# Rebalancing the key-product and weight-split work between the vector and GpSimd engines, and normalising the prompt memory keys earlier

A Trainium2 kernel in raw Bass, reviewed for correctness before it was run.

## The reference

~~~python
import jax, jax.numpy as jnp
from jax import lax
import numpy as np
D_MODEL = 1024
BATCH = 1
SEQ = 256
DEPTH = 1
DEC_BATCH = 8
DEC_SEQ = 1
PAST_LEN = 1024
PAGE_SIZE = 128
D_MIX = D_MODEL
HEAD_DIM = 64
POOL_WIDTH = D_MIX // 4
POOL_WINDOWS = (2, 4, 8, 16)
POOL_GROUP = POOL_WIDTH // len(POOL_WINDOWS)
POOL_BUF = max(POOL_WINDOWS) - 1
MOBA_WIDTH = D_MIX // 2
MOBA_HEADS = MOBA_WIDTH // HEAD_DIM
MOBA_BLOCK = 256
MOBA_TOPK = 3
MOBA_Q_CHUNK = 32
MEM_WIDTH = D_MIX - POOL_WIDTH - MOBA_WIDTH
MEM_HEADS = MEM_WIDTH // HEAD_DIM
MEM_LEN = 256
ROT_DIM = HEAD_DIM // 4
ROPE_THETA = 500000.0
D_FF = 2816
RMS_EPS = 1e-6
IN_COLS = POOL_WIDTH + 3 * MOBA_WIDTH + MEM_WIDTH
kernel_name = "hymba_pool_moba_memxattn_macaron_step"
def rmsnorm(x, g):
    xf = x.astype(jnp.float32)
    y = xf * lax.rsqrt(jnp.mean(xf * xf, axis=-1, keepdims=True) + RMS_EPS)
    return (y * g.astype(jnp.float32)).astype(x.dtype)
def rotary(x, pos):
    half = ROT_DIM // 2
    inv = jnp.power(jnp.float32(ROPE_THETA), -jnp.arange(half, dtype=jnp.float32) * (2.0 / ROT_DIM))
    ang = pos.astype(jnp.float32)[:, None] * inv[None, :]
    cos = jnp.cos(ang)[None, :, None, :]
    sin = jnp.sin(ang)[None, :, None, :]
    xr = x[..., :ROT_DIM].astype(jnp.float32)
    x1, x2 = xr[..., :half], xr[..., half:]
    rot = jnp.concatenate([x1 * cos - x2 * sin, x2 * cos + x1 * sin], axis=-1).astype(x.dtype)
    return jnp.concatenate([rot, x[..., ROT_DIM:]], axis=-1)
def swiglu_ffn(x, g, w_in, w_out):
    gate, up = jnp.split(rmsnorm(x, g) @ w_in, 2, axis=-1)
    return (jax.nn.silu(gate) * up) @ w_out
def pool_mixer(u, buf, pos, pool_w, pool_scale):
    B, T, C = u.shape
    ext = jnp.concatenate([buf, u], axis=1).astype(jnp.float32)
    cs = jnp.concatenate([jnp.zeros((B, 1, C), jnp.float32), jnp.cumsum(ext, axis=1)], axis=1)
    end = cs[:, POOL_BUF + 1:]
    means = []
    for gi, w in enumerate(POOL_WINDOWS):
        sl = slice(gi * POOL_GROUP, (gi + 1) * POOL_GROUP)
        start = cs[:, POOL_BUF + 1 - w: POOL_BUF + 1 - w + T, sl]
        cnt = jnp.minimum(w, pos + 1).astype(jnp.float32)[None, :, None]
        means.append((end[..., sl] - start) / cnt)
    pooled = (jnp.concatenate(means, axis=-1) - ext[:, POOL_BUF:]).astype(u.dtype)
    pg = pooled.reshape(B, T, len(POOL_WINDOWS), POOL_GROUP)
    y = jnp.einsum("btgc,gcd->btgd", pg, pool_w).reshape(B, T, C) * pool_scale
    new_buf = ext[:, -POOL_BUF:].astype(u.dtype)
    return y, new_buf
def moba_attention(q, k, v, q_pos):
    B, Q, H, Dh = q.shape
    L = k.shape[1]
    nb = max(-(-L // MOBA_BLOCK), MOBA_TOPK)
    pad = nb * MOBA_BLOCK - L
    kb = jnp.pad(k, ((0, 0), (0, pad), (0, 0), (0, 0))).reshape(B, nb, MOBA_BLOCK, H, Dh)
    vb = jnp.pad(v, ((0, 0), (0, pad), (0, 0), (0, 0))).reshape(B, nb, MOBA_BLOCK, H, Dh)
    kmean = jnp.mean(kb.astype(jnp.float32), axis=2)
    qc = min(MOBA_Q_CHUNK, Q)
    n_ch = -(-Q // qc)
    qpad = n_ch * qc - Q
    qs = jnp.pad(q, ((0, 0), (0, qpad), (0, 0), (0, 0))).reshape(B, n_ch, qc, H, Dh).transpose(1, 0, 2, 3, 4)
    ps = jnp.pad(q_pos, (0, qpad), mode="edge").reshape(n_ch, qc)
    bi = jnp.arange(B)[:, None, None]
    hi = jnp.arange(H)[None, :, None]
    blk_pos = jnp.arange(MOBA_BLOCK, dtype=jnp.int32)
    scale = Dh ** -0.5
    def one_chunk(args):
        qch, pch = args
        qf = qch.astype(jnp.float32)
        own = pch // MOBA_BLOCK
        s = jnp.einsum("bqhd,bnhd->bhqn", qf, kmean)
        fully_past = jnp.arange(nb)[None, :] < own[:, None]
        s = jnp.where(fully_past[None, None], s, -jnp.inf)
        top_s, top_i = lax.top_k(s, MOBA_TOPK)
        idx = jnp.concatenate([top_i, jnp.broadcast_to(own[None, None, :, None], (B, H, qc, 1))], axis=-1)
        masks = [jnp.isfinite(top_s[..., i])[..., None] for i in range(MOBA_TOPK)]
        own_pos = own[:, None] * MOBA_BLOCK + blk_pos[None, :]
        masks.append((own_pos <= pch[:, None])[None, None])
        logits = []
        for i in range(MOBA_TOPK + 1):
            ks = kb[bi, idx[..., i], :, hi].astype(jnp.float32)
            lg = jnp.einsum("bqhd,bhqkd->bhqk", qf, ks) * scale
            logits.append(jnp.where(masks[i], lg, -jnp.inf))
        p = jax.nn.softmax(jnp.concatenate(logits, axis=-1), axis=-1)
        p = p.reshape(B, H, qc, MOBA_TOPK + 1, MOBA_BLOCK)
        out = sum(jnp.einsum("bhqk,bhqkd->bqhd", p[:, :, :, i], vb[bi, idx[..., i], :, hi].astype(jnp.float32))
                  for i in range(MOBA_TOPK + 1))
        return out.astype(q.dtype)
    out = lax.map(one_chunk, (qs, ps))
    return out.transpose(1, 0, 2, 3, 4).reshape(B, n_ch * qc, H, Dh)[:, :Q]
def mem_attention(q, mk, mv):
    lg = jnp.einsum("bthd,bmhd->bhtm", q.astype(jnp.float32), mk.astype(jnp.float32)) * (HEAD_DIM ** -0.5)
    p = jax.nn.softmax(lg, axis=-1)
    return jnp.einsum("bhtm,bmhd->bthd", p, mv.astype(jnp.float32)).astype(q.dtype)
def mem_kv(mem, mem_norm, mem_w_kv, mem_k_norm):
    B, M, _ = mem.shape
    mk, mv = jnp.split(rmsnorm(mem, mem_norm) @ mem_w_kv, 2, axis=-1)
    mk = rmsnorm(mk.reshape(B, M, MEM_HEADS, HEAD_DIM), mem_k_norm)
    return mk, mv.reshape(B, M, MEM_HEADS, HEAD_DIM)
def trunk_layer(x, pos, k_past, v_past, pool_buf, mk, mv,
                ffn1_norm, ffn1_w_in, ffn1_w_out, mix_norm, w_in, pool_w, pool_scale,
                q_norm, k_norm, mem_q_norm, w_out, ffn2_norm, ffn2_w_in, ffn2_w_out):
    B, T, _ = x.shape
    x = x + 0.5 * swiglu_ffn(x, ffn1_norm, ffn1_w_in, ffn1_w_out)
    h = rmsnorm(x, mix_norm)
    proj = h @ w_in
    c1 = POOL_WIDTH
    c2 = c1 + MOBA_WIDTH
    c3 = c2 + MOBA_WIDTH
    c4 = c3 + MOBA_WIDTH
    u, q, k, v, qm = proj[..., :c1], proj[..., c1:c2], proj[..., c2:c3], proj[..., c3:c4], proj[..., c4:]
    y_pool, new_buf = pool_mixer(u, pool_buf, pos, pool_w, pool_scale)
    q = rotary(rmsnorm(q.reshape(B, T, MOBA_HEADS, HEAD_DIM), q_norm), pos)
    k = rotary(rmsnorm(k.reshape(B, T, MOBA_HEADS, HEAD_DIM), k_norm), pos)
    v = v.reshape(B, T, MOBA_HEADS, HEAD_DIM)
    k_all = jnp.concatenate([k_past, k], axis=1)
    v_all = jnp.concatenate([v_past, v], axis=1)
    y_moba = moba_attention(q, k_all, v_all, pos).reshape(B, T, MOBA_WIDTH)
    qm = rmsnorm(qm.reshape(B, T, MEM_HEADS, HEAD_DIM), mem_q_norm)
    y_mem = mem_attention(qm, mk, mv).reshape(B, T, MEM_WIDTH)
    x = x + jnp.concatenate([y_pool, y_moba, y_mem], axis=-1) @ w_out
    x = x + 0.5 * swiglu_ffn(x, ffn2_norm, ffn2_w_in, ffn2_w_out)
    return x, k, v, new_buf
def setup_inputs(seed: int = 0) -> dict:
    key = jax.random.key(seed)
    ks = jax.random.split(key, 32)
    n_pages = PAST_LEN // PAGE_SIZE
    n_used = DEC_BATCH * n_pages
    n_phys = n_used + n_used // 4
    f32 = jnp.float32
    def nrm(k, shape, scale=1.0):
        return jax.random.normal(k, shape, f32) * scale
    def gain(k, shape):
        return 1.0 + 0.05 * jax.random.normal(k, shape, f32)
    page_table = jax.random.permutation(ks[8], n_phys)[:n_used].reshape(DEC_BATCH, n_pages).astype(jnp.int32)
    return {
        "x_prompt": nrm(ks[0], (BATCH, SEQ, D_MODEL)),
        "x_sample": nrm(ks[1], (DEC_BATCH, DEC_SEQ, D_MODEL)),
        "mem_prompt": nrm(ks[2], (BATCH, MEM_LEN, D_MODEL)),
        "cache_k": nrm(ks[3], (DEPTH, n_phys, PAGE_SIZE, MOBA_HEADS, HEAD_DIM)),
        "cache_v": nrm(ks[4], (DEPTH, n_phys, PAGE_SIZE, MOBA_HEADS, HEAD_DIM)),
        "cache_mem_k": nrm(ks[5], (DEPTH, DEC_BATCH, MEM_LEN, MEM_HEADS, HEAD_DIM)),
        "cache_mem_v": nrm(ks[6], (DEPTH, DEC_BATCH, MEM_LEN, MEM_HEADS, HEAD_DIM)),
        "state_pool": nrm(ks[7], (DEPTH, DEC_BATCH, POOL_BUF, POOL_WIDTH)),
        "page_table": page_table,
        "ffn1_norm": gain(ks[9], (DEPTH, D_MODEL)),
        "ffn1_w_in": nrm(ks[10], (DEPTH, D_MODEL, 2 * D_FF), D_MODEL ** -0.5),
        "ffn1_w_out": nrm(ks[11], (DEPTH, D_FF, D_MODEL), D_FF ** -0.5),
        "mix_norm": gain(ks[12], (DEPTH, D_MODEL)),
        "w_in": nrm(ks[13], (DEPTH, D_MODEL, IN_COLS), D_MODEL ** -0.5),
        "pool_w": nrm(ks[14], (DEPTH, len(POOL_WINDOWS), POOL_GROUP, POOL_GROUP), POOL_GROUP ** -0.5),
        "pool_scale": 1.0 + 0.1 * jax.random.normal(ks[15], (DEPTH, POOL_WIDTH), f32),
        "q_norm": gain(ks[16], (DEPTH, HEAD_DIM)),
        "k_norm": gain(ks[17], (DEPTH, HEAD_DIM)),
        "mem_norm": gain(ks[18], (DEPTH, D_MODEL)),
        "mem_w_kv": nrm(ks[19], (DEPTH, D_MODEL, 2 * MEM_WIDTH), D_MODEL ** -0.5),
        "mem_q_norm": gain(ks[20], (DEPTH, HEAD_DIM)),
        "mem_k_norm": gain(ks[21], (DEPTH, HEAD_DIM)),
        "w_out": nrm(ks[22], (DEPTH, D_MIX, D_MODEL), D_MIX ** -0.5),
        "ffn2_norm": gain(ks[23], (DEPTH, D_MODEL)),
        "ffn2_w_in": nrm(ks[24], (DEPTH, D_MODEL, 2 * D_FF), D_MODEL ** -0.5),
        "ffn2_w_out": nrm(ks[25], (DEPTH, D_FF, D_MODEL), D_FF ** -0.5),
    }
def reference(x_prompt, x_sample, mem_prompt, cache_k, cache_v, cache_mem_k, cache_mem_v, state_pool, page_table,
              ffn1_norm, ffn1_w_in, ffn1_w_out, mix_norm, w_in, pool_w, pool_scale, q_norm, k_norm,
              mem_norm, mem_w_kv, mem_q_norm, mem_k_norm, w_out, ffn2_norm, ffn2_w_in, ffn2_w_out):
    n_p, t_p, _ = x_prompt.shape
    n_s, t_s, _ = x_sample.shape
    past_len = page_table.shape[1] * PAGE_SIZE
    pos_p = jnp.arange(t_p, dtype=jnp.int32)
    pos_s = past_len + jnp.arange(t_s, dtype=jnp.int32)
    empty_kv = jnp.zeros((n_p, 0, MOBA_HEADS, HEAD_DIM), x_prompt.dtype)
    empty_buf = jnp.zeros((n_p, POOL_BUF, POOL_WIDTH), x_prompt.dtype)
    hp, hs = x_prompt, x_sample
    kp_l, vp_l, mkp_l, mvp_l, bp_l, ks_l, vs_l, bs_l = [], [], [], [], [], [], [], []
    for l in range(DEPTH):
        lw = (ffn1_norm[l], ffn1_w_in[l], ffn1_w_out[l], mix_norm[l], w_in[l], pool_w[l], pool_scale[l],
              q_norm[l], k_norm[l], mem_q_norm[l], w_out[l], ffn2_norm[l], ffn2_w_in[l], ffn2_w_out[l])
        mk_p, mv_p = mem_kv(mem_prompt, mem_norm[l], mem_w_kv[l], mem_k_norm[l])
        hp, kp, vp, bp = trunk_layer(hp, pos_p, empty_kv, empty_kv, empty_buf, mk_p, mv_p, *lw)
        k_past = cache_k[l][page_table].reshape(n_s, past_len, MOBA_HEADS, HEAD_DIM)
        v_past = cache_v[l][page_table].reshape(n_s, past_len, MOBA_HEADS, HEAD_DIM)
        hs, ksn, vsn, bs = trunk_layer(hs, pos_s, k_past, v_past, state_pool[l], cache_mem_k[l], cache_mem_v[l], *lw)
        kp_l.append(kp); vp_l.append(vp); mkp_l.append(mk_p); mvp_l.append(mv_p); bp_l.append(bp)
        ks_l.append(ksn); vs_l.append(vsn); bs_l.append(bs)
    return (hp, hs, jnp.stack(kp_l), jnp.stack(vp_l), jnp.stack(mkp_l), jnp.stack(mvp_l), jnp.stack(bp_l),
            jnp.stack(ks_l), jnp.stack(vs_l), jnp.stack(bs_l))
_drawn_inputs = setup_inputs
def setup_inputs(seed=0):
    import zlib
    import numpy as np
    out = dict(_drawn_inputs(seed))
    spreads = {}
    factors = {'q_norm': 8.0, 'mem_q_norm': 8.0, 'ffn2_norm': 3.218}
    for name, (base, spread) in spreads.items():
        noise = np.random.default_rng([zlib.crc32(name.encode()), seed]).standard_normal(out[name].shape)
        drawn = base * np.exp(spread * noise) if base else spread * noise
        out[name] = __import__('jax').numpy.asarray(drawn.astype(out[name].dtype))
    for name, factor in factors.items():
        out[name] = (out[name] * factor).astype(out[name].dtype)
    return out
~~~

## The kernel before

This version passed the check below.

Parts that the change does not touch are left out, as marked.

~~~python
from contextlib import ExitStack
import concourse.bass as bass
from concourse import mybir
import numpy as np
F32 = mybir.dt.float32
F32R = mybir.dt.float32r
BF16 = mybir.dt.bfloat16
I32 = mybir.dt.int32
ALU = mybir.AluOpType
ACT = mybir.ActivationFunctionType
AX = mybir.AxisListType
ds = bass.ds
P = 128
D = 1024
KT = D // P
DFF = 2816
HT = DFF // P
NS = 8
NP = 256
N = NS + NP
POOL, MOBA, MEM = 256, 512, 256
HD = 64
MH, CH = MOBA // HD, MEM // HD
PAST, PAGE, BLOCK = 1024, 128, 256
PAGES = PAST // PAGE
BLOCKS = PAST // BLOCK
EPS = 1e-6
SCALE = HD ** -0.5
NEG = -1e30
WINDOWS = (2, 4, 8, 16)
BUF = 15
EDGE = 16
ROT, HALF_ROT, THETA = 16, 8, 500000.0
RING = 4
U_MEM = 0
U_FFN1 = U_MEM + 4
U_WIN = U_FFN1 + 3 * HT
U_MIX = U_WIN + 16
U_FFN2 = U_MIX + KT
U_END = U_FFN2 + 3 * HT
LEAD = 2
X_BANKS = (5, 6, 7, 0, 1, 2, 3, 4)
M_ORDER = (4, 5, 6, 7, 0, 1, 2, 3)
J_ORDER = (2, 3, 0, 1)
KV_SLOTS = 4
QB = 3
HELD = 6
KV_STREAM = ([("k", b) for b in range(NS)] + [("mk", 0)] + [("v", b) for b in range(4)] + [("mv", 0)] +
             [("v", b) for b in range(4, NS)])
KV_AT = {kb: n for n, kb in enumerate(KV_STREAM)}
GP_PAGES = 6
def shape_constants():
    c = {}
    c["ident"] = np.eye(P, dtype=np.float32)
    c["causal"] = np.where(np.arange(P)[None, :] <= np.arange(P)[:, None], 0.0, NEG).astype(np.float32)
    inv = np.power(np.float32(THETA), -np.arange(HALF_ROT, dtype=np.float32) * np.float32(2.0 / ROT)).astype(np.float32)
    pos = np.concatenate([np.arange(NP), np.full(P, PAST)]).astype(np.float32).reshape(3, P)
    ang = (pos.T[:, :, None] * inv[None, None, :]).astype(np.float32)
    c["rope"] = np.stack([np.cos(ang), np.sin(ang)], axis=1).astype(np.float32)
    band = np.zeros((P, 2, 4, NP), np.float32)
    samp = np.zeros((P, 4, NS), np.float32)
    for g, w in enumerate(WINDOWS):
        for t in range(NP):
# ... lines 64 to 81 left out
    c["rank"] = np.tile(np.arange(1, BLOCKS + 1, dtype=np.float32), (32, 1))
    return c
def layer(nc, a):
    ctx = ExitStack()
    with ctx:
        cursor = [1152]
        def place(name, shape, dt=F32, at=None):
            size = 4 * int(np.prod(shape[1:]))
            if at is None:
# ... lines 91 to 93 left out
        def sem(name):
            return ctx.enter_context(nc.semaphore(name))
# ... lines 96 to 181 left out
        banks = ctx.enter_context(nc.psum_tensor("banks", [P, 8, 512], F32))
# ... lines 183 to 215 left out
        MID_STORES = 8
# ... lines 217 to 230 left out
        V_ORDER = [0, 1, 2, 3, "mem", 4, 5, 6, 7]
        def raw_level(n, i):
            return 16 * (n // RING + 1) + 16 * i + (16 if n >= U_WIN + 12 else 0)
        Y_GROUPS = ((0, 1), (1, 1), (2, 1), (0, 0), (1, 0), (2, 0))
# ... lines 235 to 243 left out
        Y_BANKS = (4, 5, 6, 7, 0, 1)
        act_engine = [None]
        QUERY_AT = (4, 6, 7, 9, 11, 13)
        TURN_BANKS = (0, 1, 2, 0, 2, 3)
        V_DONE = (4, 5, 9)
        ROWS_DONE = (3, 4, 7)
        PCOLS_DONE = (2, 3, 5)
# ... lines 251 to 271 left out
        def _(sp):
# ... lines 273 to 345 left out
            def load_projection(r):
                j = J_ORDER[r % 4]
                if r < 12:
                    c0 = POOL + MOBA * (r // 4)
                    load_unit(U_WIN, r, 0, w_in[:, 2 * j:2 * j + 2, c0:c0 + 512])
                    return
                sp.wait_ge(lo_ready, U_WIN + r - RING + 1)
                dst = raw[:, (U_WIN + r) % RING, :].rearrange("p (k c) -> p k c", k=2)
                last = POOL + 3 * MOBA
                sp.dma_start(dst[:, :, 0:256], w_in[:, 2 * j:2 * j + 2, 0:256]).then_inc(raw_loaded[(U_WIN + r) % RING], 16)
                sp.dma_start(dst[:, :, 256:512], w_in[:, 2 * j:2 * j + 2, last:last + 256])\
                    .then_inc(raw_loaded[(U_WIN + r) % RING], 16)
            for r in range(13):
                load_projection(r)
# ... lines 360 to 369 left out
            for n in range(7, len(KV_STREAM)):
                load_kv(n)
            sp.wait_ge(nrm_ready, 7)
            sp.wait_ge(proj_evac, 12)
            sp.dma_start(a["k_out"][0, 0].rearrange("(t p) h d -> p t (h d)", p=P), kp[:]).then_inc(mid_stored, 16)
            sp.dma_start(a["v_out"][0, 0].rearrange("(t p) h d -> p t (h d)", p=P), vp[:]).then_inc(mid_stored, 16)
            sp.dma_start(a["mk_out"][0, 0].rearrange("(t p) h d -> p t (h d)", p=P), mem_kv[:, :, 0:256])\
# ... lines 377 to 379 left out
            sp.dma_start(a["buf_out"][0, 0], up[P - BUF:P, 1, 0:POOL]).then_inc(mid_stored, 16)
            sp.dma_start(a["ks_out"][0, :, 0].rearrange("b h d -> b (h d)"), ks[:]).then_inc(mid_stored, 16)
            sp.dma_start(a["vs_out"][0, :, 0].rearrange("b h d -> b (h d)"), vs[:]).then_inc(mid_stored, 16)
            sp.dma_start(a["state_out"][0, :, BUF - 1, :], us[:, 0:POOL]).then_inc(mid_stored, 16)
            for j in range(4, KT):
                load_unit(U_MIX, j, 0, w_mix[:, j:j + 1, :])
            ffn_in_units(1, 0, 11)
            ffn_out_units(1)
            for g, (rows_, half) in enumerate(Y_GROUPS):
                sp.wait_ge(y_ready[g], 1)
                c0 = half * 512
                dst = a["y_sample"][:, 0, c0:c0 + 512] if rows_ == 0 else a["y_prompt"][0, (rows_ - 1) * P:rows_ * P, c0:c0 + 512]
                sp.dma_start(dst, kv[0:dst.shape[0], g // 3, rows_ * 512:(rows_ + 1) * 512]).then_inc(stored, 16)
            sp.wait_ge(mid_stored, 16 * MID_STORES)
            sp.wait_ge(stored, 16 * 7)
        @block.gpsimd
        def _(pool):
            pool.memset(pool_wd[:], 0.0).then_inc(const_set, 1)
            pool.memset(ones[:], 1.0).then_inc(const_set, 1)
            pool.memset(eps_col[:], EPS).then_inc(const_set, 1)
            pool.memset(dummy[:], 1.0).then_inc(const_set, 1)
            def norm_lo(inst, src, hi, lo, cols, order):
                for idx, m in enumerate(order):
                    pool.wait_ge(xhi_ready, KT * inst + idx + 1)
                    pool.tensor_tensor(lo[:, m, :], src[:, m, 0:cols], hi[:, m, :].bitcast(F32), ALU.subtract)\
                        .then_inc(xlo_ready, 1)
            norm_lo(0, m_tmp, m_hi, m_lo, NP, range(KT))
            norm_lo(1, tmp, x_hi, x_lo, N, range(KT))
            norm_lo(2, tmp, x_hi, x_lo, N, M_ORDER)
            for b in range(NS + 4):
                pool.wait_ge(qb_ready, b + 1)
                if b < NS:
                    slot = kv_wait(pool, "k", b)
                    k_rows = kv[:, slot, 0:GP_PAGES * 512].rearrange("p (t c) -> p t c", c=512)
                    pool.tensor_tensor(k_rows, k_rows, qb[:, b % QB, :].unsqueeze(1).to_broadcast([P, GP_PAGES, 512]),
                                       ALU.mult).then_inc(gp_done, 1)
                else:
                    g = b - NS
                    slot = kv_wait(pool, "mk", 0)
                    m_keys = kv[:, slot, g * 1024:(g + 1) * 1024].rearrange("p (b t c) -> p b t c", b=2, t=2)
                    q_two = qb[:, b % QB, :].rearrange("p (b c) -> p b c", b=2).unsqueeze(2).to_broadcast([P, 2, 2, 256])
                    pool.tensor_tensor(m_keys, m_keys, q_two, ALU.mult).then_inc(gp_done, 1)
            norm_lo(3, tmp, x_hi, x_lo, N, M_ORDER)
        @block.scalar
        def _(act):
            def split(n0, j=0, i=0):
                n = n0 + j
                act.wait_ge(raw_loaded[n % RING], raw_level(n, i))
                if not (isinstance(i, int) and n + 4 * i < RING):
                    act.wait_ge(w_used, 4 * i + n - RING + 1)
                act.activation(w_hi[:, n % RING, :], raw[:, n % RING, :], ACT.Copy).then_inc(hi_ready, 1)
            def norm_squares(inst, src, cols, order, ready, base):
                if inst > 1:
                    act.wait_ge(xlo_ready, KT * inst)
                for idx, m in enumerate(order):
                    act.wait_ge(ready, base + idx + 1)
                    act.activation(tmp[:, m, 0:cols], src[:, m, :], ACT.Square).then_inc(sq_ready, 1)
            def norm_root(inst, cols, bk):
                act.wait_ge(ss_ready, inst + 1)
                act.activation(root[:, 0:cols], bank[bk][:, 0:cols], ACT.Sqrt, bias=eps_col[:, 0:1],
                               scale=1.0 / D).then_inc(root_ready, 1)
            def norm_hi(inst, dst, src, cols, order):
                for idx, m in enumerate(order):
                    act.wait_ge(xn_ready, KT * inst + idx + 1)
                    act.activation(dst[:, m, :], src[:, m, 0:cols], ACT.Copy).then_inc(xhi_ready, 1)
            def silu(f, c, s):
# ... lines 446 to 449 left out
            def ffn(f):
# ... lines 451 to 457 left out
                with act.Fori(0, 5) as i:
                    for j in range(4):
                        split(n0 + 2 * HT + LEAD, j, i)
            def turned(groups):
                for g in groups:
                    dst = (qT, qT, kT, kT, qmT, mkT)[g]
                    act.wait_ge(qk_turned, g + 1)
                    half = 2 * (g % 2) if g < 4 else 0
                    act.activation(dst[:, half:half + 2, :].rearrange("p k c -> p (k c)"), bank[TURN_BANKS[g]][:, :],
                                   ACT.Copy).then_inc(qkT_ready, 1)
            def head_sd(inst, nrows, width):
                act.wait_ge(var_ready, inst + 1)
                act.activation(sd_h[0:nrows, 0:width], var_h[0:nrows, 0:width], ACT.Sqrt).then_inc(sd_ready, 1)
            def head_squares(inst, buf):
                if inst:
                    act.wait_ge(var_ready, inst)
                act.activation(sq_h[0:buf.shape[0], 0:buf.shape[1], 0:buf.shape[2]], buf, ACT.Square).then_inc(sqh_ready, 1)
            def evac(nb_, tts=range(3)):
                for tt in tts:
                    if tt < 2:
                        act.wait_ge(proj_done, 2 * nb_ + tt + 1)
                    else:
                        act.wait_ge(w_used, U_WIN + 4 * nb_ + 4)
                    src = bank[3 * (nb_ % 2) + tt]
                    if tt == 0:
                        act.activation((qs, ks, vs, us)[nb_][:], src[0:NS, :], ACT.Copy).then_inc(proj_evac, 1)
                    else:
                        act.activation((qp, kp, vp, up)[nb_][:, tt - 1, :], src[:, :], ACT.Copy).then_inc(proj_evac, 1)
            def queries(b):
                act.wait_ge(qb_psum, b + 1)
                if b >= QB:
                    act.wait_ge(k_used, b - QB + 1)
                act.activation(qb[:, b % QB, :], bank[6][:, :], ACT.Copy).then_inc(qb_ready, 1)
            act_engine[0] = act
            act.wait_ge(const_set, 4)
# ... lines 493 to 497 left out
            for k in range(KT):
                act.wait_ge(memT_ready, k // 2 + 1)
                act.activation(m_tmp[:, k, :], memT[:, k, :], ACT.Square).then_inc(sq_ready, 1)
            split(0)
            norm_squares(1, xT, N, range(KT), res_ready, 0)
            norm_root(0, NP, 6)
            norm_hi(0, m_hi, m_tmp, NP, range(KT))
            split(1)
            split(2)
            norm_root(1, N, 7)
            norm_hi(1, x_hi, tmp, N, range(KT))
            split(3)
            split(4)
            split(5)
            ffn(0)
            table(ACT.Sqrt, 1)
            for r in range(3):
                split(U_WIN + r)
            norm_squares(2, xT, N, M_ORDER, res_ready, KT)
            norm_root(2, N, 4)
            norm_hi(2, x_hi, tmp, N, M_ORDER)
            split(U_WIN + 3)
            evac(0, [0])
            act.wait_ge(proj_evac, 1)
            head_squares(0, qs[:].unsqueeze(1))
            split(U_WIN + 4)
            head_sd(0, NS, MH)
            split(U_WIN + 5)
            split(U_WIN + 6)
            queries(0)
            split(U_WIN + 7)
            evac(0, [1, 2])
            queries(1)
            act.wait_ge(proj_evac, 3)
            head_squares(1, qp[:])
            split(U_WIN + 8)
            queries(2)
            head_sd(1, P, 2 * MH)
            split(U_WIN + 9)
            split(U_WIN + 10)
            queries(3)
            split(U_WIN + 11)
            evac(1)
            queries(4)
            act.wait_ge(proj_evac, 6)
            head_squares(2, ks[:].unsqueeze(1))
            head_sd(2, NS, MH)
            head_squares(3, kp[:])
            split(U_WIN + 12)
            head_sd(3, P, 2 * MH)
            queries(5)
            split(U_WIN + 13)
            split(U_WIN + 14)
            queries(6)
            split(U_WIN + 15)
            evac(2)
            split(U_MIX)
            queries(7)
            split(U_MIX + 1)
            evac(3, [0])
            act.wait_ge(proj_evac, 10)
            head_squares(4, us[:, 256:512].unsqueeze(1))
            act.activation(ext[0:NS, :], us[:, 0:POOL], ACT.Copy).then_inc(ext_ready, 1)
            evac(3, [1, 2])
            head_sd(4, NS, CH)
            turned(range(4))
            head_squares(5, mem_kv[:, :, 0:256])
            head_sd(5, P, 2 * CH)
            head_squares(6, up[:, :, 256:512])
            head_sd(6, P, 2 * CH)
            table(ACT.Exp, 2)
            for what, k in steps("scalar"):
                if what == "XM":
                    turned((4, 5))
                elif what == "POOL":
                    for pr in range(2) if k == 0 else ():
                        act.wait_ge(pooled_psum, pr + 1)
                        act.activation(sg[:, pr, :], bank[4 + pr][:, 0:N], ACT.Copy).then_inc(pooled_ready, 1)
                    for pr in range(2) if k == 1 else ():
                        act.wait_ge(pool_psum, pr + 1)
# ... lines 578 to 595 left out
                elif what == "HX":
                    act.wait_ge(pv_done, k + 1)
                    act.activation(tmp[:, 2 + k, NS:N], bank[7][:, 0:NP], ACT.Copy).then_inc(head_ready, 1)
                elif what == "L":
                    if k + 2 < NS + 4:
# ... lines 601 to 631 left out
            for m in range(KT):
                act.activation(x_hi[:, m, :], tmp[:, m, :], ACT.Copy).then_inc(cat_hi, 1)
            table(ACT.Sqrt, 1)
            for r in range(2, KT + 2):
# ... lines 636 to 643 left out
        def _(vec):
# ... lines 645 to 649 left out
            def split(n0, j=0, i=0):
                n = n0 + j
                vec.wait_ge(hi_ready, 4 * i + n + 1)
                vec.tensor_tensor(w_lo[:, n % RING, :], raw[:, n % RING, :], w_hi[:, n % RING, :].bitcast(F32),
                                  ALU.subtract).then_inc(lo_ready, 1)
            def norm(inst, src, g0, dst, cols, order):
                vec.wait_ge(root_ready, inst + 1)
                vec.reciprocal(rstd[:, 0:cols], root[:, 0:cols]).then_inc(rstd_ready, 1)
                vec.wait_ge(rstd_ready, inst + 1)
                for m in order:
                    vec.scalar_tensor_tensor(out=dst[:, m, 0:cols], in0=src[:, m, :], scalar=gains[:, g0 + m:g0 + m + 1],
                                             in1=rstd[:, 0:cols], op0=ALU.mult, op1=ALU.mult).then_inc(xn_ready, 1)
            def residual(inst, last, weight):
                for idx, m in enumerate(M_ORDER):
                    if idx < KT - 1:
                        vec.wait_ge(out_done, (KT - 1) * inst + idx + 1)
                    else:
                        vec.wait_ge(w_used, last + 1)
                    vec.scalar_tensor_tensor(out=xT[:, m, :], in0=bank[m][:, 0:N], scalar=weight, in1=xT[:, m, :],
                                             op0=ALU.mult, op1=ALU.add).then_inc(res_ready, 1)
            def ffn(f):
                n0 = (U_FFN1, U_FFN2)[f]
                with vec.Fori(0, HT // 2) as i:
                    for s in range(2):
# ... lines 674 to 677 left out
                        vec.tensor_tensor(h_tmp[:, s, :], sg[:, s, :], bank[2 * s + 1][:, 0:N], ALU.mult)\
                            .then_inc(gu_free, 1)
                        vec.wait_ge(gu_free, c + (HT * f + 3))
                        vec.tensor_copy(h_hi[:, ds(c, 1), :].rearrange("p a n -> p (a n)"), h_tmp[:, s, :]).then_inc(hhi_ready, 1)
                        vec.wait_ge(hhi_ready, c + (HT * f + 1))
                        vec.tensor_tensor(h_lo[:, ds(c, 1), :].rearrange("p a n -> p (a n)"), h_tmp[:, s, :],
                                          h_hi[:, ds(c, 1), :].rearrange("p a n -> p (a n)").bitcast(F32), ALU.subtract)\
                            .then_inc(h_ready, 1)
                with vec.Fori(0, 5) as i:
                    for j in range(4):
                        split(n0 + 2 * HT + LEAD, j, i)
            def heads_var(inst, nrows, nt, nh):
                vec.wait_ge(sqh_ready, inst + 1)
                if inst:
                    vec.wait_ge(sd_ready, inst)
                chain(vec.tensor_reduce(ss_h[0:nrows, 0:nt * nh].rearrange("p (t h) -> p t h", t=nt),
                                        sq_h[0:nrows, 0:nt, 0:nh * HD].rearrange("p t (h d) -> p t h d", d=HD), AX.X, ALU.add))
                vec.tensor_scalar(var_h[0:nrows, 0:nt * nh], ss_h[0:nrows, 0:nt * nh], 1.0 / HD, EPS, ALU.mult, ALU.add)\
                    .then_inc(var_ready, 1)
            def heads_scale(inst, buf, nt, nh, gain, rope_at):
                nrows = buf.shape[0]
                vec.wait_ge(sd_ready, inst + 1)
                chain(vec.reciprocal(rs_h[0:nrows, 0:nt * nh], sd_h[0:nrows, 0:nt * nh]))
                heads = buf.rearrange("p t (h d) -> p t h d", d=HD)
                for step in range(2):
                    for t in range(nt):
                        r = rs_h[0:nrows, t * nh:(t + 1) * nh].unsqueeze(2).to_broadcast([nrows, nh, HD]) if step == 0 \
                            else head_gain[0:nrows, gain, :].unsqueeze(1).to_broadcast([nrows, nh, HD])
                        one = vec.tensor_tensor(heads[:, t], heads[:, t], r, ALU.mult)
                        if step and rope_at is None and t == nt - 1:
                            one.then_inc(nrm_ready, 1)
                        elif t < nt - 1:
                            one.then_inc(vec_step, 1)
# ... lines 711 to 725 left out
                vec.tensor_tensor(x1, r[0], r[1], ALU.subtract)
                vec.tensor_tensor(x2, r[2], r[3], ALU.add).then_inc(nrm_ready, 1)
            def own_keys(hf):
                if hf == 0:
                    chain(vec.tensor_tensor(y_rows_s[0:NS, :], qs[:], ks[:], ALU.mult))
                    chain(vec.tensor_reduce(own8[:], y_rows_s[0:NS, :].rearrange("p (h d) -> p h d", d=HD), AX.X, ALU.add))
                else:
                    vec.wait_ge(lt_psum, 1)
                vec.tensor_tensor(own_e[:], delta[:, 4 * hf:4 * hf + 4, :], own8[:].unsqueeze(1).to_broadcast([NS, 4, MH]),
                                  ALU.mult).then_inc(own_ready, 1)
            def key_logits(b):
                if b < NS:
                    slot = kv_wait(vec, "k", b)
                    vec.wait_ge(qb_ready, b + 1)
                    part = kv[:, slot, GP_PAGES * 512:PAGES * 512].rearrange("p (t c) -> p t c", c=512)
                    chain(vec.tensor_tensor(part, part, qb[:, b % QB, :].unsqueeze(1)
                                            .to_broadcast([P, PAGES - GP_PAGES, 512]), ALU.mult))
                    vec.tensor_reduce(logits[:, GP_PAGES:PAGES, b, :],
                                      part.rearrange("p t (h d) -> p t h d", d=HD), AX.X, ALU.add)
                    vec.wait_ge(gp_done, b + 1)
                    part = kv[:, slot, 0:GP_PAGES * 512].rearrange("p (t h d) -> p t h d", d=HD, h=MH)
                    vec.tensor_reduce(logits[:, 0:GP_PAGES, b, :], part, AX.X, ALU.add).then_inc(k_used, 1)
                else:
                    g = b - NS
                    slot = KV_AT[("mk", 0)] % KV_SLOTS
                    vec.wait_ge(gp_done, b + 1)
                    m_keys = kv[:, slot, g * 1024:(g + 1) * 1024].rearrange("p (b t h d) -> p t b h d", b=2, t=2, h=CH)
                    for t in range(2):
                        red = vec.tensor_reduce(logits_m[:, t, 2 * g:2 * g + 2, :], m_keys[:, t], AX.X, ALU.add)
                    red.then_inc(k_used, 1)
            vec.wait_ge(g_turned, 1)
            vec.tensor_copy(gains[:], bank[4][:, 0:34]).then_inc(gains_ready, 1)
            for m in range(KT):
                vec.wait_ge(x_turned, m + 1)
# ... lines 760 to 763 left out
            split(1)
            split(2)
            vec.wait_ge(xhi_ready, KT)
            norm(1, xT, 0, tmp, N, range(KT))
            split(3)
            split(4)
            split(5)
            vec.wait_ge(kvm_done, 1)
            vec.tensor_copy(mem_kv[:, 0, :], bank[4][:, :]).then_inc(gu_free, 1)
            vec.wait_ge(w_used, 4)
            vec.tensor_copy(mem_kv[:, 1, :], bank[5][:, :]).then_inc(gu_free, 1)
            ffn(0)
            for r in range(2):
                split(U_WIN + r)
            residual(0, U_WIN - 1, 0.5)
            split(U_WIN + 2)
            norm(2, xT, 8, tmp, N, M_ORDER)
            split(U_WIN + 3)
            vec.wait_ge(c_loaded, 16 * 12)
            vec.tensor_copy(ident_b[:], ident[:]).then_inc(mask_ready, 1)
            vec.tensor_copy(causal_b[:], causal[:]).then_inc(mask_ready, 1)
            heads_var(0, NS, 1, MH)
            split(U_WIN + 4)
            heads_scale(0, qs[:].unsqueeze(1), 1, MH, 0, 2)
            for r in range(5, 8):
                split(U_WIN + r)
            key_logits(0)
            split(U_WIN + 8)
            heads_var(1, P, 2, MH)
            split(U_WIN + 9)
            heads_scale(1, qp[:], 2, MH, 0, 0)
            split(U_WIN + 10)
            key_logits(1)
            split(U_WIN + 11)
            heads_var(2, NS, 1, MH)
            key_logits(2)
            heads_scale(2, ks[:].unsqueeze(1), 1, MH, 1, 2)
            heads_var(3, P, 2, MH)
            split(U_WIN + 12)
            heads_scale(3, kp[:], 2, MH, 1, 0)
            split(U_WIN + 13)
            key_logits(3)
            own_keys(0)
            split(U_WIN + 14)
            split(U_WIN + 15)
            key_logits(4)
            split(U_MIX)
            key_logits(5)
            split(U_MIX + 1)
            heads_var(4, NS, 1, CH)
            heads_scale(4, us[:, 256:512].unsqueeze(1), 1, CH, 2, None)
            heads_var(5, P, 2, CH)
            heads_scale(5, mem_kv[:, :, 0:256], 2, CH, 3, None)
            heads_var(6, P, 2, CH)
            heads_scale(6, up[:, :, 256:512], 2, CH, 2, None)
            for what, k in steps("vector"):
                if what == "L":
                    key_logits(k)
                elif what == "HA":
                    vec.wait_ge(sc_ready, k + 1)
                    if k < MH // 2:
                        vec.tensor_reduce(mx[:, k % 2, :, 0], banks[:, 0:2, 0:P], AX.X, ALU.max).then_inc(vec_step, 1)
                        chained[0] += 1
                        chain(vec.tensor_reduce(mx[:, k % 2, :, 1], banks[:, 0:2, NP:2 * NP], AX.X, ALU.max))
                    else:
                        chain(vec.tensor_reduce(mx[:, k % 2], banks[:, 0:2, :].rearrange("p h (t c) -> p h t c", t=2), AX.X, ALU.max))
                    vec.tensor_scalar(nb[:, k % 2], mx[:, k % 2], -SCALE, None, ALU.mult).then_inc(nb_ready, 1)
                elif what == "HB":
                    vec.wait_ge(exp_done, 4 * k + 4)
# ... lines 833 to 842 left out
                elif what == "SB":
# ... lines 844 to 857 left out
                    chain(vec.tensor_reduce(stats[:, 14:15], rows[:, 0:width], AX.X, ALU.max))
                    vec.tensor_scalar(stats[:, 15:16], stats[:, 14:15], -SCALE, None, ALU.mult).then_inc(smn_ready, 1)
                elif what == "SC":
                    width = PAST + 1 if k != 1 else NP
# ... lines 862 to 877 left out
                            for b4 in range(4):
                                first = b4 * (P + MH) + two
                                some = vec.tensor_copy(tmp[r, 2:6, 2 * k + b4],
                                                       bank[5][r, first:first + 3 * 34 + 1:34])
                        else:
                            for hp in range(2):
                                first = 34 * hp + two
                                some = vec.tensor_copy(tmp[r, 6 + hp, 0:NS], bank[5][r, first:first + 7 * 68 + 1:68])
                        some.then_inc(ys_ready, 1)
            for m in range(KT):
                vec.wait_ge(cat_hi, m + 1)
                vec.tensor_tensor(x_lo[:, m, :], tmp[:, m, :], x_hi[:, m, :].bitcast(F32), ALU.subtract).then_inc(cat_lo, 1)
            for r in range(2, KT + 2):
                split(U_MIX + r)
            residual(1, U_FFN2 - 1, 1.0)
            norm(3, xT, 24, tmp, N, M_ORDER)
            vec.wait_ge(mid_stored, 16 * MID_STORES)
            ffn(1)
            residual(2, U_END - 1, 0.5)
            for g in range(0, 6, 2):
                y_rows(vec, g)
        @block.tensor
        def _(pe):
            def three(out, lhs, rhs, start, stop):
                pe.matmul(out, lhs[0], rhs[0], start=start, stop=False)
                pe.matmul(out, lhs[0], rhs[1], start=False, stop=False)
                return pe.matmul(out, lhs[1], rhs[0], start=False, stop=stop)
            def weights(slot, c0, c1):
                return w_hi[:, slot, c0:c1], w_lo[:, slot, c0:c1]
            def sum_squares(inst, cols, order, bk):
                for idx, m in enumerate(order):
                    pe.wait_ge(sq_ready, KT * inst + idx + 1)
                    mm = pe.matmul(bank[bk][:, 0:cols], ones[:], (tmp if inst else m_tmp)[:, m, 0:cols],
                                   start=(idx == 0), stop=(idx == KT - 1))
# ... lines 912 to 914 left out
            def ffn(f):
                n0, inst = (U_FFN1, U_FFN2)[f], (1, 3)[f]
                order = list((range(KT), M_ORDER)[f])
                with pe.Fori(0, HT // 2) as i:
                    for s in range(2):
                        pe.wait_ge(gu_free, i * 2 + (s + HT * f + 1))
                        for half in range(2):
                            j = 2 * s + half
                            pe.wait_ge(lo_ready, i * 4 + (n0 + j + 1))
                            for idx, k in enumerate(order):
                                if j == 0:
                                    pe.wait_ge(xlo_ready, KT * inst + idx + 1)
                                mm = three(bank[j][:, 0:N], weights((n0 + j) % RING, k * P, (k + 1) * P),
                                           (x_hi[:, k, :], x_lo[:, k, :]), idx == 0, idx == KT - 1)
# ... lines 929 to 938 left out
                for k in range(HT - 4, HT):
                    outer(n0 + k, n0 + k, hidden(k), False, k == HT - 1, None, lambda k=k: pe.wait_ge(h_ready, HT * f + k + 1))
            def outer(n, unit, x, start, stop, first_of, ready):
                pe.wait_ge(lo_ready, unit + 1)
                ready()
                for idx, m in enumerate(M_ORDER):
                    if first_of is not None and m == 0:
                        pe.wait_ge(gu_free, 2 + HT * (first_of + 1))
                    mm = three(bank[m][:, 0:N], weights(n % RING, m * P, (m + 1) * P), x, start, stop)
                    if stop and idx < KT - 1:
                        mm.then_inc(out_done, 1)
                mm.then_inc(w_used, 1)
            def project(nb_, j, tts=range(3)):
                r = 4 * nb_ + j
                if j == 0 and nb_ >= 2:
                    pe.wait_ge(proj_evac, 3 * (nb_ - 1))
                pe.wait_ge(lo_ready, U_WIN + r + 1)
                for tt in tts:
                    c0 = (0, NS, NS + P)[tt]
                    for kk in range(2):
                        k = 2 * J_ORDER[j] + kk
                        if nb_ == 0 and tt == 0:
                            pe.wait_ge(xlo_ready, 2 * KT + 2 * j + kk + 1)
                        mm = three(bank[3 * (nb_ % 2) + tt][:, :], (x_hi[:, k, c0:c0 + P], x_lo[:, k, c0:c0 + P]),
                                   weights((U_WIN + r) % RING, kk * 512, kk * 512 + 512), j + kk == 0, j + kk == 4)
                    if j == 3 and tt < 2:
                        mm.then_inc(proj_done, 1)
                if 2 in tts:
                    mm.then_inc(w_used, 1)
            def turns(groups):
                pe.wait_ge(nrm_ready, 4 if groups[0] == 0 else 7)
                for g in groups:
                    if g == 0:
                        pe.wait_ge(proj_evac, 9)
                    if g == 3:
                        pe.wait_ge(qkT_ready, 1)
                    if g == 4:
                        pe.wait_ge(qkT_ready, 3)
                    if g == 5:
                        pe.wait_ge(proj_evac, 12)
                    src, c0 = ((qp, 0), (qp, 256), (kp, 0), (kp, 256), (up, 256), (mem_kv, 0))[g]
                    for hh in range(2):
                        for t in range(2):
                            mm = turn(bank[TURN_BANKS[g]][:, hh * NP + t * P:hh * NP + (t + 1) * P],
                                      src[:, t, c0 + hh * P:c0 + (hh + 1) * P])
                    mm.then_inc(qk_turned, 1)
            def queries(b):
                pe.wait_ge(nrm_ready, 1 if b < NS else 5)
                if b:
                    pe.wait_ge(qb_ready, b)
                if b < NS:
                    pe.matmul(bank[6][:, :], delta[:, b, 0:1].to_broadcast([NS, P]), qs[:], start=True, stop=True)\
                        .then_inc(qb_psum, 1)
                else:
                    for two in range(2):
                        mm = pe.matmul(bank[6][:, two * 256:two * 256 + 256],
                                       delta[:, 2 * (b - NS) + two, 0:1].to_broadcast([NS, P]), us[:, 256:512],
                                       start=True, stop=True)
                    mm.then_inc(qb_psum, 1)
            pe.wait_ge(id_loaded, 16)
# ... lines 999 to 1021 left out
            for j in range(4):
                pe.wait_ge(lo_ready, j + 1)
                for t in range(2):
                    for kk in range(2):
                        k = 2 * j + kk
                        if t == 0:
                            pe.wait_ge(xlo_ready, k + 1)
                        mm = three(bank[4 + t][:, :], (m_hi[:, k, t * P:(t + 1) * P], m_lo[:, k, t * P:(t + 1) * P]),
                                   weights(j, kk * 512, kk * 512 + 512), k == 0, k == KT - 1)
# ... lines 1031 to 1034 left out
            sum_squares(2, N, M_ORDER, 4)
            pe.wait_ge(c_loaded, 16 * 12)
            for j in range(4):
                project(0, j, [0])
# ... lines 1039 to 1202 left out
_INS = ["x_prompt", "x_sample", "mem_prompt", "cache_k", "cache_v", "cache_mem_k", "cache_mem_v", "state_pool", "page_table",
        "ffn1_norm", "ffn1_w_in", "ffn1_w_out", "mix_norm", "w_in", "pool_w", "pool_scale", "q_norm", "k_norm",
        "mem_norm", "mem_w_kv", "mem_q_norm", "mem_k_norm", "w_out", "ffn2_norm", "ffn2_w_in", "ffn2_w_out"]
_OUTS = [("y_prompt", (1, NP, D)), ("y_sample", (NS, 1, D)), ("k_out", (1, 1, NP, MH, HD)), ("v_out", (1, 1, NP, MH, HD)),
         ("mk_out", (1, 1, NP, CH, HD)), ("mv_out", (1, 1, NP, CH, HD)), ("buf_out", (1, 1, BUF, POOL)),
         ("ks_out", (1, NS, 1, MH, HD)), ("vs_out", (1, NS, 1, MH, HD)), ("state_out", (1, NS, BUF, POOL))]
def kernel(**inputs):
# ... lines 1210 to 1214 left out
    for name, arr in list(given.items()) + list(shape_constants().items()):
        arrays[f"in_{name}"] = arr
        views[name] = nc.dram_tensor(f"in_{name}", arr.shape, mybir.dt.from_np(arr.dtype), kind="ExternalInput").ap()
    for name, shape in _OUTS:
        views[name] = nc.dram_tensor(f"out_{name}", shape, F32, kind="ExternalOutput").ap()
# ... lines 1220 to 1223 left out
~~~

## The change

The change takes load off the vector engine during the projection and attention phase. GpSimd multiplies seven of eight key pages for the last four samples and also computes the low halves of the first two `w_mix` units. The head norm of the prompt memory keys moves to the end of the first FFN, where the vector and scalar engines have slack, and it uses `tmp` for its squares. The head-norm instances are renumbered to match, and waits on `nrm_ready` and `lo_ready` are adjusted.

~~~diff
--- before.py
+++ after.py
@@ -47,9 +47,9 @@
 HELD = 6
 KV_STREAM = ([("k", b) for b in range(NS)] + [("mk", 0)] + [("v", b) for b in range(4)] + [("mv", 0)] +
              [("v", b) for b in range(4, NS)])
 KV_AT = {kb: n for n, kb in enumerate(KV_STREAM)}
-GP_PAGES = 6
+GP_PAGES = (6,) * 4 + (7,) * 4
 def shape_constants():
     c = {}
     c["ident"] = np.eye(P, dtype=np.float32)
     c["causal"] = np.where(np.arange(P)[None, :] <= np.arange(P)[:, None], 0.0, NEG).astype(np.float32)
@@ -409,11 +409,17 @@
             for b in range(NS + 4):
                 pool.wait_ge(qb_ready, b + 1)
                 if b < NS:
                     slot = kv_wait(pool, "k", b)
-                    k_rows = kv[:, slot, 0:GP_PAGES * 512].rearrange("p (t c) -> p t c", c=512)
-                    pool.tensor_tensor(k_rows, k_rows, qb[:, b % QB, :].unsqueeze(1).to_broadcast([P, GP_PAGES, 512]),
+                    k_rows = kv[:, slot, 0:GP_PAGES[b] * 512].rearrange("p (t c) -> p t c", c=512)
+                    pool.tensor_tensor(k_rows, k_rows, qb[:, b % QB, :].unsqueeze(1).to_broadcast([P, GP_PAGES[b], 512]),
                                        ALU.mult).then_inc(gp_done, 1)
+                    if b == 6:
+                        for n in (U_MIX, U_MIX + 1):
+                            pool.wait_ge(hi_ready, n + 1)
+                            pool.wait_ge(lo_ready, n)
+                            pool.tensor_tensor(w_lo[:, n % RING, :], raw[:, n % RING, :], w_hi[:, n % RING, :].bitcast(F32),
+                                               ALU.subtract).then_inc(lo_ready, 1)
                 else:
                     g = b - NS
                     slot = kv_wait(pool, "mk", 0)
                     m_keys = kv[:, slot, g * 1024:(g + 1) * 1024].rearrange("p (b t c) -> p b t c", b=2, t=2)
@@ -470,9 +476,9 @@
                 act.activation(sd_h[0:nrows, 0:width], var_h[0:nrows, 0:width], ACT.Sqrt).then_inc(sd_ready, 1)
             def head_squares(inst, buf):
                 if inst:
                     act.wait_ge(var_ready, inst)
-                act.activation(sq_h[0:buf.shape[0], 0:buf.shape[1], 0:buf.shape[2]], buf, ACT.Square).then_inc(sqh_ready, 1)
+                act.activation((sq_h if inst else tmp)[0:buf.shape[0], 0:buf.shape[1], 0:buf.shape[2]], buf, ACT.Square).then_inc(sqh_ready, 1)
             def evac(nb_, tts=range(3)):
                 for tt in tts:
                     if tt < 2:
                         act.wait_ge(proj_done, 2 * nb_ + tt + 1)
@@ -510,42 +516,47 @@
             split(4)
             split(5)
             ffn(0)
             table(ACT.Sqrt, 1)
-            for r in range(3):
-                split(U_WIN + r)
+            act.wait_ge(gu_free, 2)
+            act.wait_ge(xlo_ready, 2 * KT)
+            head_squares(0, mem_kv[:, :, 0:256])
+            head_sd(0, P, 2 * CH)
+            split(U_WIN)
+            split(U_WIN + 1)
+            split(U_WIN + 2)
             norm_squares(2, xT, N, M_ORDER, res_ready, KT)
             norm_root(2, N, 4)
             norm_hi(2, x_hi, tmp, N, M_ORDER)
             split(U_WIN + 3)
             evac(0, [0])
             act.wait_ge(proj_evac, 1)
-            head_squares(0, qs[:].unsqueeze(1))
+            head_squares(1, qs[:].unsqueeze(1))
             split(U_WIN + 4)
-            head_sd(0, NS, MH)
+            head_sd(1, NS, MH)
             split(U_WIN + 5)
             split(U_WIN + 6)
             queries(0)
             split(U_WIN + 7)
             evac(0, [1, 2])
             queries(1)
             act.wait_ge(proj_evac, 3)
-            head_squares(1, qp[:])
+            head_squares(2, qp[:])
             split(U_WIN + 8)
             queries(2)
-            head_sd(1, P, 2 * MH)
+            head_sd(2, P, 2 * MH)
             split(U_WIN + 9)
             split(U_WIN + 10)
             queries(3)
             split(U_WIN + 11)
             evac(1)
             queries(4)
             act.wait_ge(proj_evac, 6)
-            head_squares(2, ks[:].unsqueeze(1))
-            head_sd(2, NS, MH)
-            head_squares(3, kp[:])
+            head_squares(3, ks[:].unsqueeze(1))
+            head_sd(3, NS, MH)
+            head_squares(4, kp[:])
             split(U_WIN + 12)
-            head_sd(3, P, 2 * MH)
+            head_sd(4, P, 2 * MH)
             queries(5)
             split(U_WIN + 13)
             split(U_WIN + 14)
             queries(6)
@@ -555,15 +566,13 @@
             queries(7)
             split(U_MIX + 1)
             evac(3, [0])
             act.wait_ge(proj_evac, 10)
-            head_squares(4, us[:, 256:512].unsqueeze(1))
+            head_squares(5, us[:, 256:512].unsqueeze(1))
             act.activation(ext[0:NS, :], us[:, 0:POOL], ACT.Copy).then_inc(ext_ready, 1)
             evac(3, [1, 2])
-            head_sd(4, NS, CH)
+            head_sd(5, NS, CH)
             turned(range(4))
-            head_squares(5, mem_kv[:, :, 0:256])
-            head_sd(5, P, 2 * CH)
             head_squares(6, up[:, :, 256:512])
             head_sd(6, P, 2 * CH)
             table(ACT.Exp, 2)
             for what, k in steps("scalar"):
@@ -690,9 +699,9 @@
                 vec.wait_ge(sqh_ready, inst + 1)
                 if inst:
                     vec.wait_ge(sd_ready, inst)
                 chain(vec.tensor_reduce(ss_h[0:nrows, 0:nt * nh].rearrange("p (t h) -> p t h", t=nt),
-                                        sq_h[0:nrows, 0:nt, 0:nh * HD].rearrange("p t (h d) -> p t h d", d=HD), AX.X, ALU.add))
+                                        (sq_h if inst else tmp)[0:nrows, 0:nt, 0:nh * HD].rearrange("p t (h d) -> p t h d", d=HD), AX.X, ALU.add))
                 vec.tensor_scalar(var_h[0:nrows, 0:nt * nh], ss_h[0:nrows, 0:nt * nh], 1.0 / HD, EPS, ALU.mult, ALU.add)\
                     .then_inc(var_ready, 1)
             def heads_scale(inst, buf, nt, nh, gain, rope_at):
                 nrows = buf.shape[0]
@@ -736,16 +745,16 @@
             def key_logits(b):
                 if b < NS:
                     slot = kv_wait(vec, "k", b)
                     vec.wait_ge(qb_ready, b + 1)
-                    part = kv[:, slot, GP_PAGES * 512:PAGES * 512].rearrange("p (t c) -> p t c", c=512)
+                    part = kv[:, slot, GP_PAGES[b] * 512:PAGES * 512].rearrange("p (t c) -> p t c", c=512)
                     chain(vec.tensor_tensor(part, part, qb[:, b % QB, :].unsqueeze(1)
-                                            .to_broadcast([P, PAGES - GP_PAGES, 512]), ALU.mult))
-                    vec.tensor_reduce(logits[:, GP_PAGES:PAGES, b, :],
+                                            .to_broadcast([P, PAGES - GP_PAGES[b], 512]), ALU.mult))
+                    vec.tensor_reduce(logits[:, GP_PAGES[b]:PAGES, b, :],
                                       part.rearrange("p t (h d) -> p t h d", d=HD), AX.X, ALU.add)
                     vec.wait_ge(gp_done, b + 1)
-                    part = kv[:, slot, 0:GP_PAGES * 512].rearrange("p (t h d) -> p t h d", d=HD, h=MH)
-                    vec.tensor_reduce(logits[:, 0:GP_PAGES, b, :], part, AX.X, ALU.add).then_inc(k_used, 1)
+                    part = kv[:, slot, 0:GP_PAGES[b] * 512].rearrange("p (t h d) -> p t h d", d=HD, h=MH)
+                    vec.tensor_reduce(logits[:, 0:GP_PAGES[b], b, :], part, AX.X, ALU.add).then_inc(k_used, 1)
                 else:
                     g = b - NS
                     slot = KV_AT[("mk", 0)] % KV_SLOTS
                     vec.wait_ge(gp_done, b + 1)
@@ -772,49 +781,47 @@
             vec.tensor_copy(mem_kv[:, 0, :], bank[4][:, :]).then_inc(gu_free, 1)
             vec.wait_ge(w_used, 4)
             vec.tensor_copy(mem_kv[:, 1, :], bank[5][:, :]).then_inc(gu_free, 1)
             ffn(0)
-            for r in range(2):
-                split(U_WIN + r)
+            vec.wait_ge(c_loaded, 16 * 12)
+            vec.tensor_copy(ident_b[:], ident[:]).then_inc(mask_ready, 1)
+            vec.tensor_copy(causal_b[:], causal[:]).then_inc(mask_ready, 1)
+            heads_var(0, P, 2, CH)
+            heads_scale(0, mem_kv[:, :, 0:256], 2, CH, 3, None)
+            split(U_WIN)
+            split(U_WIN + 1)
             residual(0, U_WIN - 1, 0.5)
             split(U_WIN + 2)
             norm(2, xT, 8, tmp, N, M_ORDER)
             split(U_WIN + 3)
-            vec.wait_ge(c_loaded, 16 * 12)
-            vec.tensor_copy(ident_b[:], ident[:]).then_inc(mask_ready, 1)
-            vec.tensor_copy(causal_b[:], causal[:]).then_inc(mask_ready, 1)
-            heads_var(0, NS, 1, MH)
+            heads_var(1, NS, 1, MH)
             split(U_WIN + 4)
-            heads_scale(0, qs[:].unsqueeze(1), 1, MH, 0, 2)
+            heads_scale(1, qs[:].unsqueeze(1), 1, MH, 0, 2)
             for r in range(5, 8):
                 split(U_WIN + r)
             key_logits(0)
             split(U_WIN + 8)
-            heads_var(1, P, 2, MH)
+            heads_var(2, P, 2, MH)
             split(U_WIN + 9)
-            heads_scale(1, qp[:], 2, MH, 0, 0)
+            heads_scale(2, qp[:], 2, MH, 0, 0)
             split(U_WIN + 10)
             key_logits(1)
             split(U_WIN + 11)
-            heads_var(2, NS, 1, MH)
+            heads_var(3, NS, 1, MH)
             key_logits(2)
-            heads_scale(2, ks[:].unsqueeze(1), 1, MH, 1, 2)
-            heads_var(3, P, 2, MH)
+            heads_scale(3, ks[:].unsqueeze(1), 1, MH, 1, 2)
+            heads_var(4, P, 2, MH)
             split(U_WIN + 12)
-            heads_scale(3, kp[:], 2, MH, 1, 0)
+            heads_scale(4, kp[:], 2, MH, 1, 0)
             split(U_WIN + 13)
             key_logits(3)
             own_keys(0)
             split(U_WIN + 14)
             split(U_WIN + 15)
             key_logits(4)
-            split(U_MIX)
             key_logits(5)
-            split(U_MIX + 1)
-            heads_var(4, NS, 1, CH)
-            heads_scale(4, us[:, 256:512].unsqueeze(1), 1, CH, 2, None)
-            heads_var(5, P, 2, CH)
-            heads_scale(5, mem_kv[:, :, 0:256], 2, CH, 3, None)
+            heads_var(5, NS, 1, CH)
+            heads_scale(5, us[:, 256:512].unsqueeze(1), 1, CH, 2, None)
             heads_var(6, P, 2, CH)
             heads_scale(6, up[:, :, 256:512], 2, CH, 2, None)
             for what, k in steps("vector"):
                 if what == "L":
@@ -886,8 +893,9 @@
                         some.then_inc(ys_ready, 1)
             for m in range(KT):
                 vec.wait_ge(cat_hi, m + 1)
                 vec.tensor_tensor(x_lo[:, m, :], tmp[:, m, :], x_hi[:, m, :].bitcast(F32), ALU.subtract).then_inc(cat_lo, 1)
+            vec.wait_ge(lo_ready, U_MIX + 2)
             for r in range(2, KT + 2):
                 split(U_MIX + r)
             residual(1, U_FFN2 - 1, 1.0)
             norm(3, xT, 24, tmp, N, M_ORDER)
@@ -965,9 +973,9 @@
                         mm.then_inc(proj_done, 1)
                 if 2 in tts:
                     mm.then_inc(w_used, 1)
             def turns(groups):
-                pe.wait_ge(nrm_ready, 4 if groups[0] == 0 else 7)
+                pe.wait_ge(nrm_ready, 5 if groups[0] == 0 else 7)
                 for g in groups:
                     if g == 0:
                         pe.wait_ge(proj_evac, 9)
                     if g == 3:
@@ -982,9 +990,9 @@
                             mm = turn(bank[TURN_BANKS[g]][:, hh * NP + t * P:hh * NP + (t + 1) * P],
                                       src[:, t, c0 + hh * P:c0 + (hh + 1) * P])
                     mm.then_inc(qk_turned, 1)
             def queries(b):
-                pe.wait_ge(nrm_ready, 1 if b < NS else 5)
+                pe.wait_ge(nrm_ready, 2 if b < NS else 6)
                 if b:
                     pe.wait_ge(qb_ready, b)
                 if b < NS:
                     pe.matmul(bank[6][:, :], delta[:, b, 0:1].to_broadcast([NS, P]), qs[:], start=True, stop=True)\
~~~

## The check

The check is the build for the chip, then a run in the instruction-level simulator with its race detector on. The run must end, and the outputs must be finite and agree with the reference within bounds. The ways it can end:

A. it passes
B. a data race: two accesses to the same memory (SBUF, PSUM or DRAM) that nothing orders, a PSUM bank conflict among them
C. a semaphore race: a wait that different increments can meet, or an increment or clear that is not ordered with a wait and can change what the wait sees
D. deadlock or hang: instructions wait on each other for ever, whether the build finds the cycle, the simulator stops, or the run times out
E. NaN or inf turns up in an output or on the way
F. wrong values: finite, but they differ from the reference by more than the check allows
G. a read of memory that was never written or still holds another tile's data, or an access out of bounds
H. the build refuses the kernel: no space, an operand or instruction that the hardware rules do not allow, or a check of the builder such as low-precision accumulation
I. the chip stops the program with an error

## The review, before the run

**`lo_ready` with two producers (highest risk).** The vector engine now increments it for units 0..U_MIX-1, GpSimd for U_MIX and U_MIX+1, and the vector engine again from U_MIX+2.
- GpSimd runs `pool.wait_ge(lo_ready, n)` before each split. Its first increment therefore follows every vector increment, and its second follows its own first.
- The vector engine runs `vec.wait_ge(lo_ready, U_MIX + 2)` before `split(U_MIX + 2)`, and no vector split lies between `split(U_WIN + 15)` and that wait.
- The increments are totally ordered, so each threshold has one meaning.

**`w_lo`, `w_hi`, `raw` slots.** GpSimd waits on `hi_ready >= n + 1`. The scalar engine's split waited on `w_used` before that, so PE is done with the old slot. Reloading `raw` for U_MIX+4 needs `lo_ready >= U_MIX + 1`, which is GpSimd's increment. The bitcast-subtract form matches the existing `norm_lo`.

**Deadlock around b == 6.** GpSimd blocks until the scalar `split(U_MIX + 1)`.
- That split follows `queries(7)`, which needs `k_used >= 5`, that is `key_logits(4)` and `gp_done >= 5`. GpSimd has already supplied that.
- It also needs PE through U_WIN+13, which depends on the vector `split(U_WIN + 13)`, earlier than `key_logits(3)`.
- `key_logits(6)` needs `gp_done >= 7`, which is incremented before the extra splits.
- The visible SP loads needing `lo_ready >= U_MIX + 1` start at `for j in range(4, KT)`, after all KV loads.
- No cycle appears.

**`tmp` as the squares buffer.**
- The last earlier readers are the scalar engine's own `norm_hi(1)` and GpSimd's `norm_lo(1)`. `act.wait_ge(xlo_ready, 2 * KT)` covers 16 increments, exactly instances 0 and 1.
- The vector engine reads it in `heads_var(0)` under `sqh_ready >= 1`, with a chained reduce.
- The next writer is `norm_squares(2)`, which waits on `res_ready` above KT. Those increments come from `residual(0)`, after `heads_var(0)` in vector order.
- The shape [128, 2, 256] fits rows of N = 264.

**`mem_kv`.** Two vector copies raise `gu_free` to 2, and the scalar engine waits for 2. The in-place scale follows `sd_ready >= 1`. The visible consumers wait for `nrm_ready >= 7`.

**Renumbered head norms.**
- The order is now mem_kv, qs, qp, ks, kp, us, up, still seven.
- PE needs qs (2), kp (5) and us (6), and the three edited thresholds say 2, 5 and 6.
- Scalar and vector sequences agree at every instance. Each `heads_var(i)` follows `heads_scale(i-1)`, so `sd_h` and `rs_h` are not overwritten early.
- Instance 1 writes `sq_h` where instance 0 did before, so any overlay of `sq_h` sees the same timing.

**Earlier `c_loaded` wait.** The vector engine now waits with `lo_ready` at U_WIN = 70 instead of 74. If SP issues the constants, they cannot follow the unbroken 13-unit projection loop: its last entry needs `lo_ready >= U_WIN + 9`, and the old wait would already have hung. Issued before the loop, they need nothing visible beyond 70.

**GP_PAGES tuple.** All visible uses index it by `b`, inside the `b < NS` branches. For b >= 4 the vector part is one page: [P, 1, 512] product, [P, 1, 8] reduction. GpSimd covers 0:3584 and the vector engine 3584:4096, disjoint and complete. `k_used` is still raised after the last reduction, which waits on `gp_done`.

**Numerics.** The arithmetic is unchanged. `tmp` is used elsewhere as plain fp32, so the memory-key squares lose no precision.

**Least trust.** The placement of small tiles is not shown. `ident_b`, `causal_b`, `ss_h`, `var_h`, `sd_h` and `rs_h` are now written while PE may still be reading `h_hi` and `h_lo` for the first FFN. If one of them overlays those, a race results. Choosing `tmp` over `sq_h` for instance 0 suggests overlays were considered, and tiles this small seldom need one. A left-out `nrm_ready` wait or scalar use of GP_PAGES is the other residue.

Chances: A 80%, B 9%, C 3%, D 3%, E 0.5%, F 2%, G 0.5%, H 1.5%, I 0.5%.

Forecast: A.

## The result

The version passed the check.

## Which parts matter

Each of these was run through the same check:

- the change without its part at lines 740 to 787 (from `part = kv[:, slot, GP_PAGES * 512:PAGES * 512].rearrange("p (t c) -> p`) of the kernel before: was refused by the build ("IndexError: slice (Some(0), Some(512), None) for dimension 2 is out of range [0, 264] for [128, 8, 264] /   line 1226, in kernel: layer(nc, views) /   line 652, in layer: @block.vector")
- the change without its part at lines 890 to 986 (from `for r in range(2, KT + 2):`) of the kernel before: failed with a data race ("RaceCondition: Single-core race (core 0) / READ(qs_115) without proper synchronization with prior op WRITE(qs_115) which is Activation instruction #157, but this READ is only synchronized with Activation instructions through #156. / Prior Instruction I-2040 : ACT Activation wait:S[proj_done]>=1 out=[dt.float32@qs_115_set:[[512, 8], [1, 512]]] in=[dt.float32@banks_set:[[4096, 8], [1, 512]], 0, 1, 0] func=ActivationFunctionType.Copy  update:S[proj_evac]++1")

## Why

The check passed, so the explanation must show what holds each moved piece. Two runs with a part left out decide some of it.

**`tmp` as a squares buffer.** Instance 0 uses `(sq_h if inst else tmp)`, so instance 0 must be narrow enough for `tmp`.
- In the run without lines 740 to 787, the vector code still called `heads_var(0, NS, 1, MH)`, which asks for 8 * 64 = 512 columns. The build refused it: slice to 512 is out of range `[0, 264] for [128, 8, 264]`. That message also gives the shape of `tmp`.
- In the full change instance 0 is `mem_kv`, with 4 * 64 = 256 columns, which fits.

The order of accesses to `tmp` also holds.
- `act.wait_ge(xlo_ready, 2 * KT)` keeps the squares behind the last `norm_lo(1)` read.
- `sqh_ready >= 1` puts the vector read after the squares.
- `head_sd(0, P, 2 * CH)` makes the scalar engine wait for `var_ready >= 1`, which follows the chained reduction of `tmp`. That comes before `norm_squares(2)` writes `tmp` again.

**Renumbered `nrm_ready`.** The order is now `mem_kv`, `qs`, `qp`, `ks`, `kp`, `us`, `up`. `queries` needs `qs` for `b < NS`, so its threshold there must be 2.
- The run without lines 890 to 986 kept `1 if b < NS else 5`. The first increment now belongs to `mem_kv`, so the wait could be met before `qs` was written.
- The detector reported a read of `qs` unordered with the Activation copy that waits for `proj_done >= 1` and writes an 8 by 512 output. That is the `evac(0, [0])` copy. The message does not print the reader; the matmul in `queries` is the one whose guard the removal weakened.
- By the same count, a threshold of 4 in `turns` would be met by `ks` before `kp` is scaled. That slip alone was not run.

**`lo_ready` with two producers.** Before the hand-over the vector engine raises it 86 times, for units 0 to 85, ending with `split(U_WIN + 15)`. GpSimd waits for `pool.wait_ge(lo_ready, n)` with n = 86 and 87, so its increments are numbers 87 and 88. `vec.wait_ge(lo_ready, U_MIX + 2)` then holds the vector engine until 88. Each count therefore stands for one unit. The second run also removed this vector wait, but it stopped first on `qs`. What the missing wait alone would do was not run.

**The GpSimd block after `b == 6`.** The scalar engine issues `queries(7)` and then `split(U_MIX + 1)`. `queries(7)` needs `k_used >= 5`, so `key_logits(4)` must have seen `gp_done >= 5`. GpSimd has raised `gp_done` to 7 before it waits for that split, so no cycle closes along this path. The same block placed after `b == 3` would leave `gp_done` at 4. GpSimd would wait for the split, and the split would wait through `key_logits(4)` for GpSimd. That was not run.

**Key pages.** Producer and consumer both slice at `GP_PAGES[b] * 512`. For b >= 4 that is 3584 of 4096 columns, so the two parts are disjoint and complete. `k_used` is raised only after the wait on `gp_done`.

**Not settled.** No run isolates the `xlo_ready` or `gu_free` wait, the new `lo_ready` waits, or the `turns` threshold. The placement of the small tiles is left out above. The pass shows that the detector reported no race there, not how the tiles are placed.

## On a chip

The pass does not show that the rebalancing saves time on a chip: the Trainium skill's page on SBUF says a GpSimd instruction that reads SBUF contends with a vector instruction that has two SBUF inputs, and both the key products and the weight splits are of that kind. No chip run is shown, so agreement of the values on hardware is also open.

## The review in hindsight

The review forecast A and was right. Its main step was following `lo_ready` and `nrm_ready` increment by increment. It listed the new head-norm order and found that "the three edited thresholds say 2, 5 and 6" match what PE needs. The run that kept the old thresholds failed on `qs`, which is what that list implies. Its line that [128, 2, 256] "fits rows of N = 264" is borne out by the shape in the build error.

One step was right but could have named a more direct guard. For the next writer of `tmp` it relied on `residual(0)` coming "after `heads_var(0)` in vector order". The review also noted "a chained reduce", and `heads_scale(0)` waits for `sd_ready` before `residual(0)` is reached. The more direct guard is in the scalar code: `head_sd(0, P, 2 * CH)` waits for `var_ready` before `norm_squares(2)` is reached. The conclusion stands.

Its least-trusted place, the overlay of small tiles on FFN buffers, could not be closed from the code printed above, and the check reported nothing there.

## What to carry to other kernels

When a numbered sequence behind one counting semaphore is reordered, list the new order and recompute every threshold that other engines wait for; the run with old thresholds left a read of `qs` unordered with its write. When a special-case buffer is chosen by instance number, check that the instance now carrying that number fits it, since the same call with 512 columns was refused against 264. When a second engine takes over some increments of a counter, look for a wait on each side of the hand-over so that every count keeps one meaning.
